# A change to a kernel

A Trainium2 kernel in Tile for eight cores. Each change is traced through the code before it is run; then its result is given, and at the end why.

## The inputs

From the reference program:

~~~python
D_MODEL = 1024
BATCH = 1
SEQ = 1024
DEPTH = 1
N_MIXERS = 4
HEAD_DIM = 64
N_Q_HEADS = D_MODEL // HEAD_DIM
N_KV_HEADS = 4
GQA_GROUP = N_Q_HEADS // N_KV_HEADS
ATTN_Q_DIM = N_Q_HEADS * HEAD_DIM
ATTN_KV_DIM = N_KV_HEADS * HEAD_DIM
ATTN_IN_DIM = ATTN_Q_DIM + 2 * ATTN_KV_DIM
SWA_WINDOW = 128
SWA_BLOCK = 128
MOBA_BLOCK = 256
MOBA_TOP_K = 3
MOBA_Q_CHUNK = 64
GLA_HEADS = 4
GLA_KEY_DIM = D_MODEL // (2 * GLA_HEADS)
GLA_VAL_DIM = D_MODEL // GLA_HEADS
GLA_GATE_RANK = 16
GLA_GATE_TEMP = 16.0
GLA_IN_DIM = 2 * GLA_HEADS * GLA_KEY_DIM + 2 * GLA_HEADS * GLA_VAL_DIM + GLA_GATE_RANK
HGRN_EXPAND = 128
HGRN_HEADS = D_MODEL // HGRN_EXPAND
HGRN_KEY_DIM = HGRN_EXPAND
HGRN_VAL_DIM = D_MODEL // HGRN_HEADS
HGRN_IN_DIM = 4 * D_MODEL
LIN_CHUNK = 64
D_FF = ((8 * D_MODEL + 3 * 256 - 1) // (3 * 256)) * 256
RMS_EPS = 1e-6
kernel_name = 'hybrid_swa_moba_gla_hgrn2_trunk'
_drawn_inputs = setup_float32
def setup_float32(seed: int = 0) -> dict:
    key = jax.random.key(0)
    ks = jax.random.split(key, 20)
    n_a, n_b, n_c, n_d = [(DEPTH - kind + N_MIXERS - 1) // N_MIXERS for kind in range(N_MIXERS)]
    def normal(k, shape):
        return jax.random.normal(k, shape, jnp.float32)
    def dense(k, shape, fan_in):
        return normal(k, shape) * (fan_in ** -0.5)
    def gain(k, shape):
        return 1.0 + 0.02 * normal(k, shape)
    return {
        'x': normal(ks[0], (BATCH, SEQ, D_MODEL)),
        'norm_mix': gain(ks[1], (DEPTH, D_MODEL)),
        'norm_ffn': gain(ks[2], (DEPTH, D_MODEL)),
        'swa_w_in': dense(ks[3], (n_a, D_MODEL, ATTN_IN_DIM), D_MODEL),
        'swa_sinks': 0.5 * normal(ks[4], (n_a, N_Q_HEADS)),
        'swa_w_out': dense(ks[5], (n_a, ATTN_Q_DIM, D_MODEL), ATTN_Q_DIM),
        'moba_w_in': dense(ks[6], (n_b, D_MODEL, ATTN_IN_DIM), D_MODEL),
        'moba_w_out': dense(ks[7], (n_b, ATTN_Q_DIM, D_MODEL), ATTN_Q_DIM),
        'gla_w_in': dense(ks[8], (n_c, D_MODEL, GLA_IN_DIM), D_MODEL),
        'gla_w_decay_up': dense(ks[9], (n_c, GLA_GATE_RANK, GLA_HEADS * GLA_KEY_DIM), GLA_GATE_RANK),
        'gla_b_decay': 0.1 * normal(ks[10], (n_c, GLA_HEADS * GLA_KEY_DIM)),
        'gla_out_norm': gain(ks[11], (n_c, GLA_VAL_DIM)),
        'gla_w_out': dense(ks[12], (n_c, GLA_HEADS * GLA_VAL_DIM, D_MODEL), GLA_HEADS * GLA_VAL_DIM),
        'hgrn_w_in': dense(ks[13], (n_d, D_MODEL, HGRN_IN_DIM), D_MODEL),
        'hgrn_lb_logits': 0.5 * normal(ks[14], (DEPTH, HGRN_HEADS * HGRN_KEY_DIM)),
        'hgrn_out_norm': gain(ks[15], (n_d, HGRN_VAL_DIM)),
        'hgrn_w_out': dense(ks[16], (n_d, HGRN_HEADS * HGRN_VAL_DIM, D_MODEL), HGRN_HEADS * HGRN_VAL_DIM),
        'ffn_w_gate_up': dense(ks[17], (DEPTH, D_MODEL, 2 * D_FF), D_MODEL),
        'ffn_w_down': dense(ks[18], (DEPTH, D_FF, D_MODEL), D_FF),
        'final_norm': gain(ks[19], (D_MODEL,)),
    }
def setup_float32(seed=0):
    import zlib
    import numpy as np
    out = dict(_drawn_inputs(seed))
    spreads = {}
    factors = {'norm_mix': 5.393, 'norm_ffn': 3.905, 'final_norm': 22.731, 'swa_sinks': 33.859}
    for name, (base, spread) in spreads.items():
        noise = np.random.default_rng([zlib.crc32(name.encode()), seed]).standard_normal(out[name].shape)
        drawn = base * np.exp(spread * noise) if base else spread * noise
        out[name] = __import__('jax').numpy.asarray(drawn.astype(out[name].dtype))
    for name, factor in factors.items():
        out[name] = (out[name] * factor).astype(out[name].dtype)
    return out
def setup_inputs():
    return {k: jnp.asarray(v).astype(jnp.bfloat16) for k, v in setup_float32(0).items()}
~~~

## The kernel

This version passes the check below.

~~~python
import functools
import concourse.bass as bass
from concourse import mybir
from concourse.kernels.custom_comms.operand import DstId, remote_transfer
from concourse.libnrt import (
    TRN2_NUM_CORES_PER_NODE,
    PhysicalAddress,
    get_dma_mask_from_physical,
    logical_to_physical_core_id,
)
from concourse.masks import make_identity
NODE = TRN2_NUM_CORES_PER_NODE
BF = mybir.dt.bfloat16
F16 = mybir.dt.float16
F32 = mybir.dt.float32
ALU = mybir.AluOpType
ACTF = mybir.ActivationFunctionType
ENG = mybir.EngineType
N_CORES = 8
TOK = 128
D = 1024
KD = D // 128
N_HEADS = 16
FH = 1408
NF = FH // 128
EPS = 1e-6
BIG = 1.0e30
SLOPES = [2.0 ** (-8.0 * (h + 1) / N_HEADS) for h in range(N_HEADS)]
GROUPS = [(0, 4), (4, 7), (7, 11)]
def input_shard_spec():
    return {
        "x": (None, ("core_a", "core_b", "hbm"), None),
        "ffn_w_down": (None, "hbm", None),
    }
@functools.cache
def _phys(node_id_4):
    return [
        logical_to_physical_core_id(lg, node_id_4, trn_type="TRN2")
        for lg in range(NODE)
    ]
def _mask(src, dst):
    return get_dma_mask_from_physical(src, dst)
def _n(mask):
    return bin(mask).count("1")
class _Arm:
    def __init__(self, arm):
        self.rank = arm.logical % N_CORES
        ph = _phys(arm.node_id_4 & 1)
        base = arm.logical - self.rank
        self.ph = [ph[base + r] for r in range(N_CORES)]
    def mask(self, src, dst):
        return _mask(self.ph[src], self.ph[dst])
    def send(self, cc, sem, dst_rank, dst, src):
        pa = PhysicalAddress.from_phys(self.ph[dst_rank])
        cc.remote_dma_fused(
            [
                remote_transfer(
                    dst_ids=[DstId(rid=pa.rid, pnc=pa.pnc)],
                    dma_engine_mask=self.mask(self.rank, dst_rank),
                    remote_sem=sem.sem,
                    src=src,
                    dst=dst,
                )
            ]
        )
def kernel(tc, ins, outs):
    nc = tc.nc
    with (
        tc.sbuf_pool(name="const", bufs=1) as cp,
        tc.sbuf_pool(name="work", bufs=3) as wp,
        tc.psum_pool(name="ps", bufs=1) as ps,
    ):
        with tc.manual_schedule():
            _kernel(tc, nc, ins, outs, cp, wp, ps)
SCHEDULE = """
q0:PE P1:DVE A1:ACT qe0:ACT P2:DVE A2:ACT q1:PE tab:ACT P3:DVE P4:DVE xt0:PE qe1:DVE
K0o:PE snk:DVE ev0b:ACT ev0a:DVE K1o:PE K0p:PE K1p:PE ke0:ACT ke1:ACT Voa:PE ke2:ACT
ke3:ACT s0:PE s1:PE r0a:DVE Vob:PE r0b:DVE x0a:ACT q2:PE r1a:DVE x0b:ACT r1b:DVE
x1a:ACT s2:PE n0:DVE d0:DVE s3:PE qe2:ACT r2a:DVE Vpa:PE x1b:ACT r2b:DVE T0:PE x2a:ACT
n1:DVE Vpb:PE d1:DVE e0:ACT r3a:DVE s4:PE T1:PE x2b:ACT r3b:DVE q3:PE r4a:DVE e1:ACT
ve:DVE x4a:ACT s5:PE n2:DVE r4b:DVE qe3:ACT p0:PE d2:POOL x3a:ACT r5a:DVE s6:PE
x3b:ACT o0:DVE r5b:DVE p1:PE x5a:ACT r6a:DVE w0:PE x4b:ACT n3:DVE d3:DVE T2:PE r6b:DVE
o1:ACT s7:PE e2:ACT T3:PE n4:DVE d4:DVE w1:PE x5b:ACT r7a:DVE p2:PE r7b:DVE e3:ACT
T4:PE o2:DVE x6a:ACT n5:DVE d5:DVE p3:PE x6b:ACT e4:DVE w2:PE o3:ACT T5:PE n6:DVE
x7a:ACT d6:DVE p4:PE w3:PE e5:ACT o4:DVE x7b:ACT T6:PE p5:PE e6:ACT w4:PE n7:DVE
d7:DVE o5:ACT T7:PE p6:PE e7:ACT tab2:ACT w5:PE o6:DVE p7:PE w6:PE o7:DVE w7:PE
"""
def _kernel(tc, nc, ins, outs, cp, wp, ps):
    sync_dep = mybir.DependencyInfo(
        mybir.DependencyClass.Sync, mybir.DependencyReason.DATA
    )
    def bank(tag, shape, dt=F32):
        bufs = 2 if tag in ("s", "pT") else 1
        return ps.tile(shape, dt, tag=tag, name=tag, bufs=bufs)
    xp_sb = cp.tile([128, D], BF, name="xp_sb")
    h2p = cp.tile([128, KD, TOK], BF, name="h2p")
    prt_o = cp.tile([128, D], BF, name="prt_o")
    prt_e = cp.tile([128, D], BF, name="prt_e")
    fin = [cp.tile([128, D], BF, name=f"fin{r}") for r in range(1, N_CORES)]
    fin_rs = cp.tile([128, N_CORES], F32, name="fin_rs")
    x_sb = cp.tile([128, D], BF, name="x_sb")
    nw = cp.tile([16, 128], BF, name="nw")
    sink_b = cp.tile([128, N_HEADS], BF, name="sink_b")
    wf = cp.tile([128, D], BF, name="wf")
    win = ins["swa_w_in"][0].rearrange("(k p) c -> p k c", p=128)
    wk = cp.tile([128, KD, 256], BF, name="wk")
    wv = cp.tile([128, KD, 256], BF, name="wv")
    wq = [cp.tile([128, KD, 256], BF, name=f"wq{i}", tag=f"wq{i}") for i in range(4)]
    issued = []
    def load(out, in_, window=4, eng=None):
        d = (eng or nc.sync).dma_start(out=out, in_=in_)
        if len(issued) >= window and eng is None:
            tc.add_manual_dep(
                d.ins, issued[-window].ins.name, sync_dep, reason="window"
            )
        issued.append(d)
        return d
    load(x_sb[:], ins["x"][0])
    def load_in(t, c, js=(0, 1), window=4):
        for j in js:
            k4 = slice(4 * j, 4 * j + 4)
            load(t[:, k4], win[:, k4, c : c + 256], window)
    load_in(wq[0], 0, (0,))
    nc.sync.dma_start(
        out=nw[0:8, :], in_=ins["norm_mix"][0].rearrange("(k p) -> k p", p=128)
    )
    nc.sync.dma_start(
        out=nw[8:16, :], in_=ins["norm_ffn"][0].rearrange("(k p) -> k p", p=128)
    )
    load_in(wq[0], 0, (1,))
    load_in(wq[1], 256, window=3)
    load_in(wk, 1024)
    nc.sync.dma_start(
        out=sink_b[:], in_=ins["swa_sinks"][0].partition_broadcast(128)
    )
    load_in(wv, 1280)
    load_in(wq[2], 512)
    load_in(wq[3], 768)
    pid = nc.sync.partition_id()
    half = nc.sync.snap((pid % 2) * FH)
    wov = ins["swa_w_out"][0].rearrange("(q j p) c -> p q j c", p=64, j=4)
    wo = [cp.tile([128, 4, D], BF, name=f"wo{P}") for P in range(2)]
    for P in range(2):
        for e in range(2):
            load(wo[P][64 * e : 64 * e + 64], wov[:, 2 * P + e])
    gu = ins["ffn_w_gate_up"][0].rearrange("(k p) c -> p k c", p=128)
    wg, wu = [], []
    for gi, (a, b) in enumerate(GROUPS):
        n = (b - a) * 128
        tg = [cp.tile([128, 4, n], BF, name=f"wg{gi}_{j}") for j in range(2)]
        tu = [cp.tile([128, 4, n], BF, name=f"wu{gi}_{j}") for j in range(2)]
        for tl, base in ((tg, 0), (tu, 2 * FH)):
            for j in range(2):
                load(
                    tl[j][:],
                    gu[:, 4 * j : 4 * j + 4, bass.ds(half + base + a * 128, n)],
                    window=3,
                )
        wg.append(tg)
        wu.append(tu)
    dist = cp.tile([128, 256], F32, name="dist")
    nc.gpsimd.iota(
        dist[:],
        pattern=[[-1, 256]],
        base=128,
        channel_multiplier=1,
        allow_small_or_imprecise_dtypes=True,
    )
    junk = cp.tile([128, D], BF, name="junk")
    wrm = cp.tile([128, 512], BF, name="wrm")
    eps_c = cp.tile([128, 1], F32, name="eps_c")
    nc.vector.memset(eps_c[:], EPS)
    warm = cp.tile([128, 1], F32, name="warm")
    ones = cp.tile([128, 128], BF, name="ones")
    def table(func):
        nc.scalar.activation(warm[:], eps_c[:], func)
    def sqrt(out, sumsq, bias=None):
        nc.scalar.activation(
            out, sumsq, ACTF.Sqrt, scale=1.0 / D, bias=eps_c[:] if bias is None else bias
        )
    def rsqrt(out, sumsq, bias=None):
        sqrt(out, sumsq, bias)
        nc.vector.reciprocal(out, out)
    kT = cp.tile([128, 4, 256], F16, name="kT", tag="t2k2")
    table(ACTF.Sqrt)
    warm_ps = bank("o", [128, 512])
    def warm_pe(n):
        for _ in range(n):
            nc.tensor.matmul(
                warm_ps[:], wrm[:, 0:128], wrm[:], start=True, stop=True
            )
    ident = cp.tile([128, 128], BF, name="ident")
    ident_h = cp.tile([128, 128], F16, name="ident_h")
    own = dist[:, 128:256]
    nc.vector.tensor_scalar(ident[:], own, 0.0, None, ALU.is_equal)
    nc.vector.tensor_scalar(ident_h[:], own, 0.0, None, ALU.is_equal)
    nc.vector.memset(wrm[:], 0.0)
    warm_pe(4)
    for lo, pattern, mult, op in (
        (128, [[-1, 128]], 1, ALU.is_ge),
        (0, [[1, 128]], -1, ALU.is_gt),
    ):
        nc.gpsimd.affine_select(
            out=dist[:, lo : lo + 128],
            in_=dist[:, lo : lo + 128],
            pattern=pattern,
            compare_op=op,
            fill=BIG,
            base=0,
            channel_multiplier=mult,
        )
    for g in range(4):
        c = 64 * (1 - g % 2)
        nc.gpsimd.memset(kT[c : c + 64, g], 0.0)
    bias = cp.tile([128, N_HEADS, 257], F32, name="bias")
    def build_bias(h):
        if h % 2:
            nc.scalar.mul(bias[:, h, 0:256], dist[:], SLOPES[h])
        else:
            nc.vector.tensor_scalar(
                bias[:, h, 0:256], dist[:], SLOPES[h], None, ALU.mult
            )
    for h in range(11):
        build_bias(h)
    nsink = cp.tile([128, N_HEADS], F32, name="nsink")
    with tc.collective(
        replica_groups=[list(range(N_CORES))],
        shared_outs=[xp_sb[:], h2p[:], prt_o[:], prt_e[:]] + [f[:] for f in fin] + [fin_rs[:]],
        sems=7 + N_CORES - 1,
    ) as cc:
        s_h2 = cc.sems[0]
        s_x = cc.sems[1]
        s_o = cc.sems[2:4]
        s_e = cc.sems[4:7]
        s_fin = cc.sems[7:]
        def switch(engine):
            for arm in tc.SwitchCoreId([engine], n=4 * NODE):
                yield _Arm(arm)
        for a in switch(ENG.Pool):
            prv, nxt = (a.rank - 1) % N_CORES, (a.rank + 1) % N_CORES
            a.send(cc, s_x, nxt, xp_sb[:], x_sb[:])
            cc.wait_inc(s_x, _n(a.mask(prv, a.rank)), acquire=[xp_sb[:]])
        x1_ps = [None, None]
        def residual():
            for j in range(2):
                x1_ps[j] = bank("xb" if j else "xa", [128, 4, TOK])
                for m in range(4):
                    c = (4 * j + m) * 128
                    nc.tensor.matmul(
                        x1_ps[j][:, m],
                        x_sb[:, c : c + 128],
                        ident[:],
                        start=(m == 0),
                        stop=False,
                        skip_group_check=True,
                    )
        nwT_ps = bank("q", [128, 16], BF)
        nwT = cp.tile([128, 16], F32, name="nwT")
        ss = cp.tile([128, 3], F32, name="ss")
        rstd = cp.tile([128, 2], F32, name="rstd")
        xn = [cp.tile([128, D], F16, name=f"xn{b}", tag=f"t2k{b}") for b in range(2)]
        junk2 = cp.tile([128, 512], BF, name="junk2")
        def sumsq_act(src, c):
            nc.scalar.activation(
                junk[:, 0:512], src[:, 0:512], ACTF.Square, accum_out=ss[:, c : c + 1]
            )
        def sumsq_dve(src):
            nc.vector.tensor_tensor_reduce(
                out=junk2[:],
                in0=src[:, 512:1024],
                in1=src[:, 512:1024],
                scale=1.0,
                scalar=0.0,
                op0=ALU.mult,
                op1=ALU.add,
                accum_out=ss[:, 2:3],
            )
        def sumsq_add(c):
            nc.vector.tensor_tensor(
                ss[:, c : c + 1], ss[:, c : c + 1], ss[:, 2:3], ALU.add
            )
        sumsq_act(x_sb, 1)
        sumsq_dve(x_sb)
        sumsq_add(1)
        rsqrt(rstd[:, 1:2], ss[:, 1:2])
        nc.vector.tensor_scalar(xn[1][:], x_sb[:], rstd[:, 1:2], None, ALU.mult)
        for h in range(11, N_HEADS):
            build_bias(h)
        for a in switch(ENG.Pool):
            if a.rank == 0:
                nc.gpsimd.memset(bias[:, :, 0:128], BIG)
        for t in (prt_o, prt_e):
            nc.gpsimd.memset(t[:], 0.0)
        hT = cp.tile([128, KD, 256], F16, name="hT")
        def xtrans(b):
            t_ps = [
                bank(tag, [128, n, TOK], F16)
                for tag, n in zip(("s", "s") if b else ("s", "o"), (5, 3))
            ]
            for k in range(KD):
                nc.tensor.transpose(
                    t_ps[k // 5][:, k % 5],
                    xn[b][:, k * 128 : k * 128 + 128],
                    ident_h[:],
                )
            return t_ps
        def evac(b, t_ps, j):
            bs = slice(128 * b, 128 * b + 128)
            if j == 0:
                nc.vector.tensor_tensor(
                    hT[:, 0:5, bs],
                    t_ps[0][:],
                    nwT[:, 0:5].unsqueeze(2).to_broadcast([128, 5, TOK]),
                    ALU.mult,
                )
            else:
                for k in range(5, 8):
                    nc.scalar.mul(hT[:, k, bs], t_ps[1][:, k - 5], nwT[:, k : k + 1])
        residual()
        warm_pe(1)
        nc.tensor.transpose(nwT_ps[:], nw[:], ident[0:16, 0:16])
        nc.vector.tensor_copy(nwT[:], nwT_ps[:])
        warm_pe(1)
        to = xtrans(1)
        warm_pe(1)
        evac(1, to, 0)
        evac(1, to, 1)
        v = cp.tile([128, 2, 256], F16, name="v")
        qT = cp.tile([128, 8, TOK], F16, name="qT")
        k_ps = [None, None]
        v_ps = []
        def kproj(P, b):
            if k_ps[P] is None:
                k_ps[P] = bank("pT", [128, 256])
            bs = slice(128 * b, 128 * b + 128)
            for k in range(KD):
                nc.tensor.matmul(
                    k_ps[P][:, bs],
                    wk[:, k, P * 128 : P * 128 + 128],
                    hT[:, k, bs],
                    start=(k == 0),
                    stop=(k == KD - 1),
                )
        def kevac(g, copy):
            P, e = divmod(g, 2)
            r = slice(64 * e, 64 * e + 64)
            copy(kT[r, g], k_ps[P][r, :])
        def vproj(b, ks):
            if not v_ps:
                v_ps.append(bank("o", [128, 2, 256]))
            for k in ks:
                nc.tensor.matmul(
                    v_ps[0][:, b],
                    hT[:, k, 128 * b : 128 * b + 128],
                    wv[:, k],
                    start=(k == 0),
                    stop=(k == KD - 1),
                )
        def vevac(copy):
            copy(v[:], v_ps[0][:])
        st_q = {}
        def qproj(i):
            q_ps = bank("q", [128, 2, TOK])
            for c in range(2):
                P, j = divmod(2 * i + c, 4)
                for k in range(KD):
                    for e in range(2):
                        nc.tensor.matmul(
                            q_ps[64 * e : 64 * e + 64, c],
                            wq[2 * P + e][:, k, 64 * j : 64 * j + 64],
                            hT[:, k, 128:256],
                            start=(k == 0),
                            stop=(k == KD - 1),
                        )
            st_q[i] = q_ps
        def qevac(i, eng):
            o, q_ps = qT[:, 2 * i : 2 * i + 2], st_q.pop(i)
            if eng == "ACT":
                nc.scalar.mul(o, q_ps[:], -0.125)
            else:
                nc.vector.tensor_scalar(o, q_ps[:], -0.125, None, ALU.mult)
        ngm = cp.tile([128, N_HEADS], F32, name="ngm")
        den = cp.tile([128, N_HEADS], F32, name="den")
        oT = cp.tile([128, KD, TOK], F16, name="oT")
        st_s, st_p, st_r, st_d, st_tp, st_t, st_o = {}, {}, {}, {}, {}, {}, {}
        def scores(t):
            s_ps = bank("s", [128, 2, 256])
            for e in range(2):
                nc.tensor.matmul(
                    s_ps[:, e], qT[:, t], kT[:, 2 * (t // 4) + e], start=True, stop=True
                )
            st_s[t] = s_ps
        def head(t, e):
            P, j = divmod(t, 4)
            return 8 * P + 4 * e + j
        def rowmax(t, e):
            h = head(t, e)
            nc.vector.tensor_tensor_reduce(
                out=bias[:, h, 0:256],
                in0=st_s[t][:, e],
                in1=bias[:, h, 0:256],
                scale=1.0,
                scalar=nsink[:, h : h + 1],
                op0=ALU.add,
                op1=ALU.min,
                accum_out=ngm[:, h : h + 1],
            )
        def exps(t, e):
            h, c = head(t, e), 2 * t + e
            if e == 0:
                st_p[t] = wp.tile([128, 2, 257], F16, name="p_sb", bufs=4)
            nc.scalar.activation(
                st_p[t][:, e],
                bias[:, h],
                ACTF.Exp,
                bias=ngm[:, h : h + 1],
                scale=-1.0,
                accum_out=den[:, c : c + 1],
            )
        def recip(t):
            st_r[t] = wp.tile([128, 2], F32, name="rd")
            nc.vector.reciprocal(st_r[t][:], den[:, 2 * t : 2 * t + 2])
        def diag(t, eng):
            dg = wp.tile([128, 2, 128], F16, name="dg")
            for e in range(2):
                (nc.gpsimd if eng == "POOL" else nc.vector).tensor_scalar(
                    dg[:, e], ident_h[:], st_r[t][:, e : e + 1], None, ALU.mult
                )
            st_d[t] = dg
        def transp(t):
            pT_ps = bank("pT", [128, 2, 2, TOK])
            for e in range(2):
                for b in range(2):
                    nc.tensor.matmul(
                        pT_ps[:, e, b],
                        st_p[t][:, e, 128 * b : 128 * b + 128],
                        st_d[t][:, e],
                        start=True,
                        stop=True,
                    )
            st_tp[t] = pT_ps
        def tevac(t, copy):
            pT_ps = st_tp.pop(t)
            pT = wp.tile([128, 2, 2, TOK], F16, name="pT")
            copy(pT[:], pT_ps[:])
            st_t[t] = pT
        def pv(t):
            if t % 4 == 0:
                st_o[0] = bank("o", [128, 4, TOK])
            o_ps = st_o[0][:, t % 4]
            for b in range(2):
                for e in range(2):
                    g = 2 * (t // 4) + e
                    nc.tensor.matmul(
                        o_ps[64 * e : 64 * e + 64, :],
                        v[:, b, g * 64 : g * 64 + 64],
                        st_t[t][:, e, b],
                        start=(b == 0),
                        stop=(b == 1),
                    )
        def oevac(t, copy):
            copy(oT[:, t], st_o[0][:, t % 4])
        def outp(t):
            for m in range(KD):
                nc.tensor.matmul(
                    x1_ps[m // 4][:, m % 4],
                    wo[t // 4][:, t % 4, m * 128 : m * 128 + 128],
                    oT[:, t],
                    start=False,
                    stop=(t == 7),
                    skip_group_check=True,
                )
        copies = {"ACT": nc.scalar.copy, "DVE": nc.vector.tensor_copy}
        xt = {}
        def run(task, eng):
            op, arg = task[0], task[1:]
            if task == "xt0":
                xt[0] = xtrans(0)
            elif task in ("ev0a", "ev0b"):
                evac(0, xt[0], int(task == "ev0b"))
            elif task == "P1":
                sumsq_dve(xp_sb)
            elif task == "A1":
                sumsq_act(xp_sb, 0)
            elif task == "P2":
                sumsq_add(0)
            elif task == "A2":
                sqrt(rstd[:, 0:1], ss[:, 0:1])
            elif task == "P3":
                nc.vector.reciprocal(rstd[:, 0:1], rstd[:, 0:1])
            elif task == "P4":
                nc.vector.tensor_scalar(
                    xn[0][:], xp_sb[:], rstd[:, 0:1], None, ALU.mult
                )
            elif task == "snk":
                nc.vector.tensor_scalar(
                    bias[:, :, 256], sink_b[:], -1.0, None, ALU.mult
                )
                nc.vector.tensor_scalar(nsink[:], sink_b[:], -1.0, None, ALU.mult)
            elif task == "tab":
                table(ACTF.Exp)
            elif task == "tab2":
                table(ACTF.Sqrt)
            elif op == "K":
                kproj(int(arg[0]), int(arg[1] == "o"))
            elif op == "V":
                ks = range(4) if arg[1] == "a" else range(4, 8)
                vproj(int(arg[0] == "o"), ks)
            elif task == "ve":
                vevac(copies[eng])
            elif task[:2] == "qe":
                qevac(int(task[2]), eng)
            elif task[:2] == "ke":
                kevac(int(task[2]), copies[eng])
            elif op == "r":
                rowmax(int(arg[0]), int(arg[1] == "b"))
            elif op == "x":
                exps(int(arg[0]), int(arg[1] == "b"))
            elif op == "d":
                diag(int(arg), eng)
            elif op == "e":
                tevac(int(arg), copies[eng])
            elif op == "o":
                oevac(int(arg), copies[eng])
            else:
                {"q": qproj, "s": scores, "n": recip, "T": transp, "p": pv, "w": outp}[
                    op
                ](int(arg))
        todo = SCHEDULE.split()
        first_rows = todo.index("r0a:DVE")
        for item in todo[:first_rows]:
            run(*item.split(":"))
        odd = nc.vector.snap(nc.vector.partition_id() % 2)
        slot = {
            n: (nc.vector.snap(odd * n), nc.vector.snap(n - odd * n)) for n in (4, 3)
        }
        odd8, even8 = nc.vector.snap(odd * KD), nc.vector.snap(KD - odd * KD)
        nc.vector.memset(ones[:], 1.0)
        for item in todo[first_rows:]:
            run(*item.split(":"))
        h2o = cp.tile([128, KD, TOK], BF, name="h2o", tag="t2k0")
        h2 = cp.tile([128, KD, TOK], BF, name="h2", tag="t2k1")
        x1b = cp.tile([128, KD, TOK], BF, name="x1b")
        sq = cp.tile([128, KD, TOK], BF, name="sq")
        for m in (4, 6):
            nc.vector.tensor_tensor(
                h2o[:, m : m + 2],
                x1_ps[1][:, m - 4 : m - 2],
                nwT[:, 8 + m : 10 + m].unsqueeze(2).to_broadcast([128, 2, TOK]),
                ALU.mult,
            )
        for m in range(4):
            nc.scalar.mul(h2o[:, m], x1_ps[0][:, m], nwT[:, 8 + m : 9 + m])
        for j in range(2):
            nc.scalar.activation(sq[:, 4 * j : 4 * j + 4], x1_ps[j][:], ACTF.Square)
        def proj(hT, w, tag, n, k_outer=False):
            acc = bank(tag, [128, n, TOK])
            order = (
                [(f, k) for k in (0, 4, 5, 1, 6, 7, 2, 3) for f in range(n)]
                if k_outer
                else [(f, k) for f in range(n) for k in range(KD)]
            )
            for f, k in order:
                nc.tensor.matmul(
                    acc[:, f],
                    w[k // 4][:, k % 4, f * 128 : f * 128 + 128],
                    hT[:, k],
                    start=(k == 0 and (f == 0 or not k_outer)),
                    stop=(k == KD - 1),
                    skip_group_check=True,
                )
            return acc
        acts = [
            cp.tile([128, 2 * (b - a), TOK], BF, name=f"act{gi}")
            for gi, (a, b) in enumerate(GROUPS)
        ]
        def put_act(gi, partner, sg, u):
            n = GROUPS[gi][1] - GROUPS[gi][0]
            nc.vector.tensor_tensor(
                acts[gi][:, bass.ds(slot[n][partner], n)], sg[:], u, ALU.mult
            )
        rstd2 = cp.tile([128, TOK], F32, name="rstd2")
        for gi in range(2):
            n = GROUPS[gi][1] - GROUPS[gi][0]
            g_ps = proj(h2o, wg[gi], "s", n, k_outer=(gi == 0))
            if gi == 0:
                ss_ps = bank("q", [128, TOK])
                for m in range(KD):
                    nc.tensor.matmul(
                        ss_ps[:], ones[:], sq[:, m], start=(m == 0), stop=(m == KD - 1)
                    )
                rsqrt(rstd2[:], ss_ps[:])
                table(ACTF.Silu)
                for m in range(KD):
                    scaled_rows = nc.vector.scalar_tensor_tensor(
                        h2[:, m],
                        x1_ps[m // 4][:, m % 4],
                        nwT[:, 8 + m : 9 + m],
                        rstd2[:],
                        ALU.mult,
                        ALU.mult,
                    )
                for a in switch(ENG.Pool):
                    a.send(cc, s_h2, a.rank ^ 1, h2p[:], h2[:])
                    cc.wait_inc(s_h2, _n(a.mask(a.rank ^ 1, a.rank)), acquire=[h2p[:]])
                wdv = ins["ffn_w_down"][0].rearrange("(k p) c -> p k c", p=128)
                wd = []
                for f in range(0, NF, 2):
                    nf = min(2, NF - f)
                    t = cp.tile([128, nf, D], BF, name=f"wd{f}")
                    d = load(t[:], wdv[:, f : f + nf, :], window=3)
                    if f == 0:
                        tc.add_manual_dep(d.ins, scaled_rows.ins.name, sync_dep, reason="h2")
                    wd.append(t)
                load(wf[:], ins["final_norm"][:].partition_broadcast(128), window=3)
                for j in range(2):
                    nc.scalar.copy(x1b[:, 4 * j : 4 * j + 4], x1_ps[j][:])
            u_ps = proj(h2o, wu[gi], "pT", n)
            sg = wp.tile([128, n, TOK], BF, name="sg")
            gs = wp.tile([128, n, TOK], F32, name="gs", bufs=2)
            ur = wp.tile([128, n, TOK], BF, name="ur")
            rb = rstd2[:].unsqueeze(1).to_broadcast([128, n, TOK])
            nc.vector.tensor_tensor(gs[:], g_ps[:], rb, ALU.mult)
            nc.scalar.activation(sg[:], gs[:], ACTF.Silu)
            nc.vector.tensor_tensor(ur[:], u_ps[:], rb, ALU.mult)
            put_act(gi, 0, sg, ur[:])
        x1n = cp.tile([128, D], BF, name="x1n", tag="t2k2")
        for j in range(2):
            n_ps = bank("xb" if j else "xa", [128, 512])
            for m in range(4):
                nc.tensor.matmul(
                    n_ps[:, m * 128 : m * 128 + 128],
                    x1b[:, 4 * j + m],
                    ident[:],
                    start=True,
                    stop=True,
                )
            nc.scalar.copy(x1n[:, 512 * j : 512 * j + 512], n_ps[:])
        h2s = cp.tile([128, 2 * KD, TOK], BF, name="h2s", tag="wq2")
        for src, first in ((h2, odd8), (h2p, even8)):
            nc.vector.tensor_copy(h2s[:, bass.ds(first, KD)], src[:])
        def scaled(gi, rows, put):
            n = GROUPS[gi][1] - GROUPS[gi][0]
            g_ps = proj(rows, wg[gi], "s", n)
            u_ps = proj(rows, wu[gi], "pT", n)
            sg = wp.tile([128, n, TOK], BF, name="sg")
            nc.scalar.activation(sg[:], g_ps[:], ACTF.Silu)
            put(sg, u_ps)
        def put_last(parity):
            def put(sg, u_ps):
                nc.vector.tensor_tensor(
                    acts[2][:, 4 * parity : 4 * parity + 4], sg[:], u_ps[:], ALU.mult
                )
            return put
        for gi in range(2):
            scaled(gi, h2p, lambda sg, u_ps: put_act(gi, 1, sg, u_ps[:]))
        scaled(2, h2s[:, KD : 2 * KD], put_last(1))
        chunks = [(0, 512), (512, 896), (896, 1024)]
        def down(acc, parity, c0, c1):
            for f in range(NF):
                gi = next(i for i, g in enumerate(GROUPS) if f < g[1])
                a, b = GROUPS[gi]
                nc.tensor.matmul(
                    acc[:],
                    acts[gi][:, parity * (b - a) + f - a],
                    wd[f // 2][:, f % 2, c0:c1],
                    start=(f == 0),
                    stop=(f == NF - 1),
                    skip_group_check=True,
                )
        def exchange(owner, sems, dst, src, cols):
            for a in switch(ENG.Pool):
                for sem, (c0, c1) in zip(sems, cols):
                    if a.rank % 2 != owner:
                        a.send(cc, sem, a.rank ^ 1, dst[:, c0:c1], src[:, c0:c1])
                    else:
                        cc.wait_inc(
                            sem, _n(a.mask(a.rank ^ 1, a.rank)), acquire=[dst[:, c0:c1]]
                        )
        x2 = cp.tile([128, D], F32, name="x2", tag="wq0")
        pout_t = cp.tile([128, 2, D], BF, name="pout", tag="wq1")
        pout = [pout_t[:, p] for p in range(2)]
        y_o = cp.tile([128, D], BF, name="y_o")
        ssf = cp.tile([128, 6], F32, name="ssf")
        rs = cp.tile([128, 2], F32, name="rs")
        halves = [slice(0, 512), slice(512, 1024)]
        d_o = [bank("o" if j else "q", [128, 512]) for j in range(2)]
        for j, cs in enumerate(halves):
            down(d_o[j], 1, 512 * j, 512 * j + 512)
            nc.scalar.copy(pout[1][:, cs], d_o[j][:])
            nc.vector.tensor_tensor(x2[:, cs], d_o[j][:], x1n[:, cs], ALU.add)
        exchange(1, s_o, prt_o, pout[1], [(0, 512), (512, 1024)])
        for j, cs in enumerate(halves):
            nc.vector.tensor_tensor(x2[:, cs], x2[:, cs], prt_o[:, cs], ALU.add)
            nc.vector.tensor_tensor_reduce(
                out=junk[:, cs],
                in0=x2[:, cs],
                in1=x2[:, cs],
                scale=1.0,
                scalar=0.0,
                op0=ALU.mult,
                op1=ALU.add,
                accum_out=ssf[:, j : j + 1],
            )
        nc.vector.tensor_scalar(
            ssf[:, 0:1], ssf[:, 0:1], 1.0 / D, EPS, ALU.mult, ALU.add
        )
        scaled(2, h2s[:, 0:KD], put_last(0))
        table(ACTF.Sqrt)
        rsqrt(rs[:, 1:2], ssf[:, 1:2], bias=ssf[:, 0:1])
        for cs in halves:
            nc.vector.scalar_tensor_tensor(
                y_o[:, cs], x2[:, cs], rs[:, 1:2], wf[:, cs], ALU.mult, ALU.mult
            )
        d_e = [
            bank(tag, [128, c1 - c0]) for tag, (c0, c1) in zip(("xa", "xb", "s"), chunks)
        ]
        x2e_t = cp.tile([128, D], F32, name="x2e", tag="wq3")
        x2e = x2e_t[:, 0:512]
        for i, (c0, c1) in enumerate(chunks):
            down(d_e[i], 0, c0, c1)
            nc.scalar.copy(pout[0][:, c0:c1], d_e[i][:])
            if i == 0:
                nc.vector.tensor_tensor(
                    x2e[:], d_e[0][:], x1n[:, 0:512], ALU.add
                )
        for a in switch(ENG.Pool):
            if a.rank % 2:
                fin_r = fin[a.rank - 1][:]
                a.send(cc, s_fin[a.rank - 1], 0, fin_r, y_o[:])
                for sem, (c0, c1) in zip(s_e, chunks):
                    a.send(cc, sem, a.rank ^ 1, prt_e[:, c0:c1], pout[0][:, c0:c1])
            else:
                for sem, (c0, c1) in zip(s_e, chunks):
                    cc.wait_inc(
                        sem, _n(a.mask(a.rank ^ 1, a.rank)), acquire=[prt_e[:, c0:c1]]
                    )
                if a.rank == 0:
                    for r in (1, 3, 5, 7):
                        cc.wait_inc(
                            s_fin[r - 1], _n(a.mask(r, 0)), acquire=[fin[r - 1][:]]
                        )
        def square(i, src):
            c0, c1 = chunks[i]
            nc.scalar.activation(
                junk[:, c0:c1], src, ACTF.Square, accum_out=ssf[:, 2 + i : 3 + i]
            )
            if i < 2:
                nc.vector.tensor_scalar(
                    ssf[:, 2 + i : 3 + i],
                    ssf[:, 2 + i : 3 + i],
                    1.0 / D,
                    ssf[:, 1 + i : 2 + i] if i else EPS,
                    ALU.mult,
                    ALU.add,
                )
        xw = cp.tile([128, D], BF, name="xw")
        lo = slice(*chunks[0])
        nc.vector.tensor_tensor(x2e[:], x2e[:], prt_e[:, lo], ALU.add)
        nc.vector.tensor_tensor(xw[:, lo], x2e[:], wf[:, lo], ALU.mult)
        square(0, x2e[:])
        for i in (1, 2):
            cs = slice(*chunks[i])
            for src in (x1n, prt_e):
                nc.tensor.matmul(
                    d_e[i][:],
                    ident[:],
                    src[:, cs],
                    start=False,
                    stop=True,
                    skip_group_check=True,
                )
            square(i, d_e[i][:])
            nc.vector.tensor_tensor(xw[:, cs], d_e[i][:], wf[:, cs], ALU.mult)
        rsqrt(rs[:, 0:1], ssf[:, 4:5], bias=ssf[:, 3:4])
        late = (2, 4, 6)
        for a in switch(ENG.Pool):
            if a.rank in late:
                r, sem = a.rank, s_fin[a.rank - 1]
                for c in (lo, slice(512, 1024)):
                    a.send(cc, sem, 0, fin[r - 1][:, c], xw[:, c])
                a.send(cc, sem, 0, fin_rs[:, r : r + 1], rs[:, 0:1])
            elif a.rank == 0:
                for r in late:
                    cc.wait_inc(
                        s_fin[r - 1],
                        3 * _n(a.mask(r, 0)),
                        acquire=[fin[r - 1][:], fin_rs[:, r : r + 1]],
                    )
        for a in switch(ENG.DVE):
            if a.rank == 0:
                for r in (0,) + late:
                    t, scale = (fin[r - 1], fin_rs[:, r : r + 1]) if r else (xw, rs[:, 0:1])
                    nc.vector.tensor_scalar(t[:], t[:], scale, None, ALU.mult)
        ov = outs[0][0].rearrange("(r p) f -> r p f", p=TOK)
        for a in switch(ENG.SP):
            if a.rank == 0:
                for r in (1, 3, 5, 7, 0) + late:
                    nc.sync.dma_start(out=ov[r], in_=fin[r - 1][:] if r else xw[:])
~~~

## The check

Each version is built for the chip and then run in the instruction-level simulator with its race detector on. The run must end, and the outputs must be finite and agree with the reference within bounds. A version can fail by a data race, a semaphore race, a deadlock, NaN or inf, wrong values, a read of memory that it has not written, or a refusal by the build. The simulator fills memory that was never written with NaN and refuses most reads of bytes that still belong to an earlier tile. Tile gives a tile its slot at its first write; tiles of one tag take their slots in the order in which the code first writes them, while other ready work may be reordered; a deadlock over slots is found when the kernel is built. The race detector takes semaphore waits and drains, with what follows from them, as order. Queue order serves between TensorE's matmuls and transposes, except in the row-tile case below; on another engine it does not order a compute instruction's write after an earlier compute instruction's read, whatever the distance. It also counts as data races, when nothing orders them, two engines on one PSUM bank and 32-partition quadrant, reads included; two matmuls from different row tiles of one tiling mode into one bank and quadrant; and two Pool instructions in which different Q7 cores both read or both write the same 16 partitions, the cores being counted from each operand's start partition. A wait on an engine's compute instruction covers its earlier compute instructions. Most reads of SBUF or PSUM bytes last written under another tensor's name are refused, padding included.

## Change 1, to the kernel above

~~~diff
--- before.py
+++ after.py
@@ -96,8 +96,7 @@
     h2p = cp.tile([128, KD, TOK], BF, name="h2p")
     prt_o = cp.tile([128, D], BF, name="prt_o")
     prt_e = cp.tile([128, D], BF, name="prt_e")
-    fin = [cp.tile([128, D], BF, name=f"fin{r}") for r in range(1, N_CORES)]
-    fin_rs = cp.tile([128, N_CORES], F32, name="fin_rs")
+    fin = [cp.tile([128, D + 2], BF, name=f"fin{r}") for r in range(1, N_CORES)]
     x_sb = cp.tile([128, D], BF, name="x_sb")
     nw = cp.tile([16, 128], BF, name="nw")
     sink_b = cp.tile([128, N_HEADS], BF, name="sink_b")
@@ -172,6 +171,7 @@
     nc.vector.memset(eps_c[:], EPS)
     warm = cp.tile([128, 1], F32, name="warm")
     ones = cp.tile([128, 128], BF, name="ones")
+    nc.vector.memset(ones[:], 1.0)
     def table(func):
         nc.scalar.activation(warm[:], eps_c[:], func)
     def sqrt(out, sumsq, bias=None):
@@ -225,7 +225,7 @@
     nsink = cp.tile([128, N_HEADS], F32, name="nsink")
     with tc.collective(
         replica_groups=[list(range(N_CORES))],
-        shared_outs=[xp_sb[:], h2p[:], prt_o[:], prt_e[:]] + [f[:] for f in fin] + [fin_rs[:]],
+        shared_outs=[xp_sb[:], h2p[:], prt_o[:], prt_e[:]] + [f[:] for f in fin],
         sems=7 + N_CORES - 1,
     ) as cc:
         s_h2 = cc.sems[0]
@@ -237,9 +237,12 @@
             for arm in tc.SwitchCoreId([engine], n=4 * NODE):
                 yield _Arm(arm)
         for a in switch(ENG.Pool):
-            prv, nxt = (a.rank - 1) % N_CORES, (a.rank + 1) % N_CORES
-            a.send(cc, s_x, nxt, xp_sb[:], x_sb[:])
-            cc.wait_inc(s_x, _n(a.mask(prv, a.rank)), acquire=[xp_sb[:]])
+            if a.rank < N_CORES - 1:
+                a.send(cc, s_x, a.rank + 1, xp_sb[:], x_sb[:])
+            if a.rank:
+                cc.wait_inc(s_x, _n(a.mask(a.rank - 1, a.rank)), acquire=[xp_sb[:]])
+            else:
+                nc.gpsimd.memset(xp_sb[:], 0.0)
         x1_ps = [None, None]
         def residual():
             for j in range(2):
@@ -526,17 +529,7 @@
                 {"q": qproj, "s": scores, "n": recip, "T": transp, "p": pv, "w": outp}[
                     op
                 ](int(arg))
-        todo = SCHEDULE.split()
-        first_rows = todo.index("r0a:DVE")
-        for item in todo[:first_rows]:
-            run(*item.split(":"))
-        odd = nc.vector.snap(nc.vector.partition_id() % 2)
-        slot = {
-            n: (nc.vector.snap(odd * n), nc.vector.snap(n - odd * n)) for n in (4, 3)
-        }
-        odd8, even8 = nc.vector.snap(odd * KD), nc.vector.snap(KD - odd * KD)
-        nc.vector.memset(ones[:], 1.0)
-        for item in todo[first_rows:]:
+        for item in SCHEDULE.split():
             run(*item.split(":"))
         h2o = cp.tile([128, KD, TOK], BF, name="h2o", tag="t2k0")
         h2 = cp.tile([128, KD, TOK], BF, name="h2", tag="t2k1")
@@ -623,6 +616,12 @@
             nc.vector.tensor_tensor(gs[:], g_ps[:], rb, ALU.mult)
             nc.scalar.activation(sg[:], gs[:], ACTF.Silu)
             nc.vector.tensor_tensor(ur[:], u_ps[:], rb, ALU.mult)
+            if gi == 0:
+                odd = nc.vector.snap(nc.vector.partition_id() % 2)
+                slot = {
+                    n: (nc.vector.snap(odd * n), nc.vector.snap(n - odd * n)) for n in (4, 3)
+                }
+                odd8, even8 = nc.vector.snap(odd * KD), nc.vector.snap(KD - odd * KD)
             put_act(gi, 0, sg, ur[:])
         x1n = cp.tile([128, D], BF, name="x1n", tag="t2k2")
         for j in range(2):
@@ -715,18 +714,17 @@
         d_e = [
             bank(tag, [128, c1 - c0]) for tag, (c0, c1) in zip(("xa", "xb", "s"), chunks)
         ]
-        x2e_t = cp.tile([128, D], F32, name="x2e", tag="wq3")
-        x2e = x2e_t[:, 0:512]
+        x2e = cp.tile([128, D], F32, name="x2e", tag="wq3")
         for i, (c0, c1) in enumerate(chunks):
             down(d_e[i], 0, c0, c1)
             nc.scalar.copy(pout[0][:, c0:c1], d_e[i][:])
-            if i == 0:
+            if i < 2:
                 nc.vector.tensor_tensor(
-                    x2e[:], d_e[0][:], x1n[:, 0:512], ALU.add
+                    x2e[:, c0:c1], d_e[i][:], x1n[:, c0:c1], ALU.add
                 )
         for a in switch(ENG.Pool):
             if a.rank % 2:
-                fin_r = fin[a.rank - 1][:]
+                fin_r = fin[a.rank - 1][:, 0:D]
                 a.send(cc, s_fin[a.rank - 1], 0, fin_r, y_o[:])
                 for sem, (c0, c1) in zip(s_e, chunks):
                     a.send(cc, sem, a.rank ^ 1, prt_e[:, c0:c1], pout[0][:, c0:c1])
@@ -738,62 +736,64 @@
                 if a.rank == 0:
                     for r in (1, 3, 5, 7):
                         cc.wait_inc(
-                            s_fin[r - 1], _n(a.mask(r, 0)), acquire=[fin[r - 1][:]]
+                            s_fin[r - 1], _n(a.mask(r, 0)), acquire=[fin[r - 1][:, 0:D]]
                         )
         def square(i, src):
             c0, c1 = chunks[i]
             nc.scalar.activation(
                 junk[:, c0:c1], src, ACTF.Square, accum_out=ssf[:, 2 + i : 3 + i]
             )
-            if i < 2:
-                nc.vector.tensor_scalar(
-                    ssf[:, 2 + i : 3 + i],
-                    ssf[:, 2 + i : 3 + i],
-                    1.0 / D,
-                    ssf[:, 1 + i : 2 + i] if i else EPS,
-                    ALU.mult,
-                    ALU.add,
-                )
-        xw = cp.tile([128, D], BF, name="xw")
-        lo = slice(*chunks[0])
-        nc.vector.tensor_tensor(x2e[:], x2e[:], prt_e[:, lo], ALU.add)
-        nc.vector.tensor_tensor(xw[:, lo], x2e[:], wf[:, lo], ALU.mult)
-        square(0, x2e[:])
-        for i in (1, 2):
-            cs = slice(*chunks[i])
-            for src in (x1n, prt_e):
-                nc.tensor.matmul(
-                    d_e[i][:],
-                    ident[:],
-                    src[:, cs],
-                    start=False,
-                    stop=True,
-                    skip_group_check=True,
-                )
-            square(i, d_e[i][:])
-            nc.vector.tensor_tensor(xw[:, cs], d_e[i][:], wf[:, cs], ALU.mult)
-        rsqrt(rs[:, 0:1], ssf[:, 4:5], bias=ssf[:, 3:4])
+        def fold(i):
+            nc.vector.tensor_scalar(
+                ssf[:, 2 + i : 3 + i],
+                ssf[:, 2 + i : 3 + i],
+                1.0 / D,
+                ssf[:, 1 + i : 2 + i] if i else EPS,
+                ALU.mult,
+                ALU.add,
+            )
+        xw = cp.tile([128, D + 2], BF, name="xw")
+        xw_rs = xw[:, D : D + 2].bitcast(F32)
+        lo, mid, hi = (slice(*c) for c in chunks)
+        for i, cs in enumerate((lo, mid)):
+            nc.vector.tensor_tensor(x2e[:, cs], x2e[:, cs], prt_e[:, cs], ALU.add)
+            square(i, x2e[:, cs])
+            if i == 0:
+                nc.vector.tensor_tensor(xw[:, lo], x2e[:, lo], wf[:, lo], ALU.mult)
+            fold(i)
+        nc.vector.tensor_tensor(xw[:, mid], x2e[:, mid], wf[:, mid], ALU.mult)
+        for src in (x1n, prt_e):
+            nc.tensor.matmul(
+                d_e[2][:],
+                ident[:],
+                src[:, hi],
+                start=False,
+                stop=True,
+                skip_group_check=True,
+            )
+        square(2, d_e[2][:])
+        rsqrt(xw_rs, ssf[:, 4:5], bias=ssf[:, 3:4])
+        nc.vector.tensor_tensor(xw[:, hi], d_e[2][:], wf[:, hi], ALU.mult)
         late = (2, 4, 6)
         for a in switch(ENG.Pool):
             if a.rank in late:
                 r, sem = a.rank, s_fin[a.rank - 1]
-                for c in (lo, slice(512, 1024)):
+                for c in (lo, slice(512, D + 2)):
                     a.send(cc, sem, 0, fin[r - 1][:, c], xw[:, c])
-                a.send(cc, sem, 0, fin_rs[:, r : r + 1], rs[:, 0:1])
             elif a.rank == 0:
                 for r in late:
                     cc.wait_inc(
-                        s_fin[r - 1],
-                        3 * _n(a.mask(r, 0)),
-                        acquire=[fin[r - 1][:], fin_rs[:, r : r + 1]],
+                        s_fin[r - 1], 2 * _n(a.mask(r, 0)), acquire=[fin[r - 1][:]]
                     )
         for a in switch(ENG.DVE):
             if a.rank == 0:
                 for r in (0,) + late:
-                    t, scale = (fin[r - 1], fin_rs[:, r : r + 1]) if r else (xw, rs[:, 0:1])
-                    nc.vector.tensor_scalar(t[:], t[:], scale, None, ALU.mult)
+                    t = fin[r - 1] if r else xw
+                    nc.vector.tensor_scalar(
+                        t[:, 0:D], t[:, 0:D], t[:, D : D + 2].bitcast(F32), None, ALU.mult
+                    )
         ov = outs[0][0].rearrange("(r p) f -> r p f", p=TOK)
         for a in switch(ENG.SP):
             if a.rank == 0:
                 for r in (1, 3, 5, 7, 0) + late:
-                    nc.sync.dma_start(out=ov[r], in_=fin[r - 1][:] if r else xw[:])
+                    nc.sync.dma_start(out=ov[r], in_=(fin[r - 1] if r else xw)[:, 0:D])
~~~

### Trace

1. Hunks in order.
 - `fin` grows to `[128, D + 2]` BF, and `fin_rs` goes.
 - `ones` memset moves up beside `eps_c`.
 - `shared_outs` loses `fin_rs`.
 - The x send becomes a line 0→1→…→7; rank 0 memsets `xp_sb`.
 - The SCHEDULE loop is no longer split; the snaps for `odd`, `slot`, `odd8`, `even8` move into the `gi == 0` trip.
 - `x2e` is a whole `[128, D]` F32 tile in tag `wq3`; chunk 1 is now also added there from `d_e[1]`.
 - Odd ranks send and acquire `fin[...][:, 0:D]`.
 - `square` is split from `fold`; `xw` becomes `[128, D + 2]` with `xw_rs` an F32 view of its last 4 bytes.
 - Late ranks send two pieces instead of three; the wait is `2 * _n`.
 - Final scaling takes its scalar from the tile's own tail; stores use `[:, 0:D]`.

2. Line of sends. Rank 0: send to 1, then `nc.gpsimd.memset(xp_sb[:], 0.0)`. Rank 3: send to 4, then wait on `_n(a.mask(2, 3))`. Rank 7: no send, wait for 6. Each rank 1..7 receives exactly one transfer and waits for exactly its count; rank 0's `s_x` is neither raised nor waited on. Can the memset meet a remote write? The only `s_x` destination is `a.rank + 1`, never 0, so nothing lands there. The readers `P1`, `A1` and `P4` see a local Pool write, which is tracked like the wait's acquire.

3. Values on rank 0. `xp_sb` = 0 gives sum of squares 0; `A2` takes sqrt(0 + 1e-6) = 1e-3, `P3` gives 1000, and `xn[0]` = 0·1000 = 0. K and V for the previous block are zero. `bias[:, :, 0:128]` is BIG on rank 0, so `exps` computes exp(−BIG + ngm) = 0 there, and zero V rows contribute 0. No inf arises, and the reference's masked block is still masked.

4. Did another transfer lean on the removed edge 7→0? `prt_o` and `prt_e` are memset on Pool and later filled by the partner `a.rank ^ 1`. The partner's send on Pool follows its `cc.wait_inc(s_h2, ...)`, raised by this core's `s_h2` send, whose `h2` comes by way of PE's wait for Pool's `d2`, which is behind the memsets on this core's Pool. That pairwise chain remains. `fin` has no local write on rank 0 before its arrivals. The x edge is not needed.

5. `ones`. The early memset is a DVE write to its own `cp` tile; its only reader is the `ss_ps` matmul, which waits on it. Its neighbours write `eps_c` and `ident`, other bytes.

6. Snaps. `put_act` uses `slot`; its first call is `put_act(0, 0, ...)`, directly after the new block. `odd8` and `even8` are first used at the `h2s` copies after the loop. `put_act(gi, 1, ...)` comes later still. The registers belong to DVE, as do all instructions that use them. The Pool switch in that trip has ended before the snap. The values are defined in time.

7. Space. Each `fin` and `xw` grows by 4 bytes, eight tiles in all, 32 bytes before padding; `fin_rs` gives back 32 bytes. `x2e` is 4096 bytes, exactly `wq3`'s 8·256·2. Growth is small.

8. Chunk 1. `down(d_e[1], 0, 512, 896)`, ACT copy to `pout`, then DVE `x2e[:, 512:896]` = `d_e[1]` + `x1n`. Do ACT and DVE read bank `xb` together? Both access the same tile, and accesses of one bank by two engines within a tensor are serialized, as in chunk 0. The Trainium skill's PSUM page counts simultaneous reads as collisions, so this order matters, and Tile supplies it. No later PE write goes into `d_e[1]`. DVE takes one PSUM input, `d_e[1]`, with `x1n` in SBUF: legal. `x2e[:, 896:1024]` is never written; are its bytes read? Reads are `[:, lo]` and `[:, mid]` only, ending at 896.

9. Chunk 2. `down` opened `d_e[2]` with `start=(f == 0)` and wrote all 128 columns, so its has-written bits are set; the two identity matmuls with `start=False` add `x1n` and `prt_e` over 896..1023. No other first matmul hits that bank in between.

10. Sums. i=0: `ssf[2]` = S0/D + EPS. i=1: `ssf[3]` = S1/D + `ssf[2]`. `square(2)` leaves S2 raw in `ssf[4]`; sqrt computes S2/D + `ssf[3]`, the full mean plus EPS once. Each fold follows its ACT write by a semaphore, and sqrt follows fold(1) through its bias. `xw` covers lo, mid and hi: 0..512, 512..896, 896..1024.

11. `xw_rs`. Byte offset 2048 from the tile start, a multiple of 4; row 2052 bytes = 513 F32 words, so the view is `[128, 1]`. ACT writes it, DVE reciprocal rewrites it in place after a wait. The following DVE write to hi covers bytes 1792..2048, disjoint. It reads `d_e[2]` after ACT's Square: the reciprocal's wait on sqrt covers the earlier ACT instruction. SBUF output and F32 dtype are legal.

12. Late sends. Pieces are `0:512` (1024 bytes) and `512:1026` (1028 bytes) to one semaphore; two transfers, wait `2 * _n(a.mask(r, 0))`. Only the full count passes, so both have landed. All 1026 columns of fin[1], fin[3] and fin[5] are written before `t[:, D : D + 2].bitcast(F32)` is read. Odd ranks send 1024 columns once, wait one count, and only `[:, 0:D]` is stored; their two tail columns stay unwritten and unread. Rank 0's own tail is `xw_rs`.

13. The tail crosses as two BF16 columns holding one fp32. Its low half can carry an all-ones exponent, a NaN pattern to a bf16 reader. Does any arithmetic read it so? The sole bf16 accesses of those columns are the DMA's source and destination, same dtype, a byte copy; DVE reads F32. The Trainium skill does not say how a checker of values treats such a copy, so some doubt stays here.

14. Final scaling. Input and output are `[:, 0:D]`, scalar at columns 1024..1025: no overlap. The pointer scalar is F32 over BF data, which the Trainium skill's VectorE page permits, since a scalar is read at its own dtype. Stores take 1024 columns, matching `ov[r]`.

15. Weighing. No unordered pair, missing count or unwritten byte was found. The riskiest new access is the F32 scalar read from `fin`'s tail on rank 0; `s_fin[r - 1], 2 * _n(a.mask(r, 0)), acquire=[fin[r - 1][:]]` closes it. The remaining doubt is the fp32 bits travelling as bf16. The forecast is a pass.

Verdict before the run: it passes the check (chance of passing: 82 in 100).

### Result

The version produced NaN or inf.

~~~text
concourse.bass_interp.WorkerFailure: Worker process crashed during simulation: 5 (exit code 1)
Worker 5 raised bass_rust.NonfiniteError: xw_6427 has 1 nan elements, 0.0015199416342412452%
~~~

## Trying a fix

Step 13 found it. 0.00152 percent is one of 65792 elements, 128*514: `xw[:, 512:1026]` read by the late send as bf16, where half of `xw_rs` makes a NaN. The transfer needs a view in which every word is finite: F32 on both sides. Worker 5 likely isn't rank 5.

~~~diff
--- before.py
+++ after.py
@@ -780,5 +780,7 @@
                 r, sem = a.rank, s_fin[a.rank - 1]
                 for c in (lo, slice(512, D + 2)):
-                    a.send(cc, sem, 0, fin[r - 1][:, c], xw[:, c])
+                    a.send(
+                        cc, sem, 0, fin[r - 1][:, c].bitcast(F32), xw[:, c].bitcast(F32)
+                    )
             elif a.rank == 0:
                 for r in late:
~~~

The F32 views hold 256 and 257 words. A packed pair takes its exponent from a finite bf16 value, and the tail word is the finite fp32 scale, so no word is NaN. Bytes, the two transfers and the count `2 * _n` are unchanged, and no space is added. The risk is a send that refuses bitcast views, or a fault hidden behind the NaN; the F32 send of the kernel before the change makes the first unlikely. Chance of passing: 88 in 100.

The patched version passed the check.

The run confirms that F32 operands get the late sends past the value check; the patched version was not run on a chip. The same bytes move in the same two transfers, with the count `2 * _n(a.mask(r, 0))`, so the patch only quiets the check. It gives up no overlap and no part of the change. The view on the `lo` piece was not tested alone, and that piece holds no scale.

## Why change 1 failed

The simulator tests what a send reads for finiteness in the operand's dtype; this follows from the message's element count and from the repair. Before the change the scale left from `rs[:, 0:1]`, an F32 tile, for `fin_rs`, so its halves were not read as BF16.

On a chip the same-dtype transfer copies bytes and the scaling reads them as F32, so only the checker objects (not run).

The trace in hindsight. Step 13 reached the exact place and asked the right question, then answered it with "same dtype, a byte copy". It assumed without support that a copy is not tested for values, and left the check's NaN rule as "some doubt". The odds could have been counted from the code: three late ranks × 128 rows, each about 1 in 256 of an all-ones exponent in the low half, give roughly a 78 % chance of at least one hit. Step 12 counted the 514-column piece's bytes but not what they mean as BF16.

Step 4 is also wrong in its reason. It says the partner's Pool send "follows its `cc.wait_inc(s_h2, ...)`", but that call executes nothing on Pool by default; uses of `h2p` wait. The dependence runs through data: each sender's `pout` comes from `acts` that `put_act(gi, 1, ...)` fills from `h2p`. No fault was reported there. Steps 1 and 12 also have the odd ranks acquire `fin` and wait for one count; they only send, and the `cc.wait_inc` on `s_fin` stands in rank 0's arm. Step 2 is wrong that rank 0's `s_x` is neither raised nor waited on: a reader of `xp_sb` after the join waits for the largest count over the arms, and the join pads an arm that announced less up to it.

To carry over. When a change packs an fp32 into columns of a BF16 tile and sends them, check the dtype of the send's operands: the simulator tests them for NaN and inf in that dtype, and the low half of an fp32 can be either when read as BF16.
